# A change to a kernel

A Trainium2 kernel in raw Bass. Each change is traced through the code before it is run; then its result is given, and at the end why.

## The inputs

From the reference program:

~~~python
D_MODEL = 2048
BATCH = 1
SEQ = 256
DEPTH = 1
DEC_BATCH = 8
DEC_SEQ = 1
PAST_LEN = 256
PAGE_SIZE = 128
N_META = 16
SB_HEADS = 16
SB_HEAD_DIM = 64
D_ATTN = SB_HEADS * SB_HEAD_DIM
SB_SCALE = SB_HEAD_DIM ** -0.5
SB_BIAS_INIT = -7.0
Q_BLOCK = 128
D_CONV = D_MODEL // 2
CONV_WIDTH = 31
PEER_HEADS = 8
PEER_N_KEYS = 128
PEER_N_EXPERTS = PEER_N_KEYS * PEER_N_KEYS
PEER_QUERY_DIM = 256
PEER_HALF = PEER_QUERY_DIM // 2
PEER_TOPK = 16
PEER_TOKEN_CHUNK = 128
IN_COLS = 3 * D_ATTN + 2 * D_CONV + 2 * D_MODEL
SPLITS = (D_ATTN, 2 * D_ATTN, 3 * D_ATTN, 3 * D_ATTN + 2 * D_CONV, 3 * D_ATTN + 2 * D_CONV + D_MODEL)
RMS_EPS = 1e-6
LN_EPS = 1e-5
kernel_name = "hybrid_stickbreak_conformer_peer_step"
_drawn_inputs = setup_inputs
def setup_inputs(seed: int = 0) -> dict:
    key = jax.random.key(seed)
    ks = jax.random.split(key, 24)
    n_pages = PAST_LEN // PAGE_SIZE
    n_used = DEC_BATCH * n_pages
    n_pool = n_used + (n_used + 3) // 4
    f32 = jnp.float32
    def nrm(k, shape, scale):
        return jax.random.normal(k, shape, f32) * scale
    page_table = jax.random.permutation(ks[0], n_pool)[:n_used].reshape(DEC_BATCH, n_pages).astype(jnp.int32)
    return {
        'x_prompt': nrm(ks[1], (BATCH, SEQ, D_MODEL), 1.0),
        'x_sample': nrm(ks[2], (DEC_BATCH, DEC_SEQ, D_MODEL), 1.0),
        'cache_k': nrm(ks[3], (DEPTH, n_pool, PAGE_SIZE, SB_HEADS, SB_HEAD_DIM), 1.0),
        'cache_v': nrm(ks[4], (DEPTH, n_pool, PAGE_SIZE, SB_HEADS, SB_HEAD_DIM), 1.0),
        'state_conv': nrm(ks[5], (DEPTH, DEC_BATCH, CONV_WIDTH - 1, D_CONV), 0.5),
        'page_table': page_table,
        'meta_tokens': nrm(ks[6], (N_META, D_MODEL), 1.0),
        'norm_mix_g': 1.0 + nrm(ks[7], (DEPTH, D_MODEL), 0.02),
        'w_in': nrm(ks[8], (DEPTH, D_MODEL, IN_COLS), D_MODEL ** -0.5),
        'sb_bias': SB_BIAS_INIT + nrm(ks[22], (DEPTH, SB_HEADS), 0.1),
        'w_dw': nrm(ks[9], (DEPTH, CONV_WIDTH, D_CONV), CONV_WIDTH ** -0.5),
        'b_dw': nrm(ks[10], (DEPTH, D_CONV), 0.02),
        'conv_ln_g': 1.0 + nrm(ks[11], (DEPTH, D_CONV), 0.02),
        'conv_ln_b': nrm(ks[12], (DEPTH, D_CONV), 0.02),
        'w_branch_attn': nrm(ks[13], (DEPTH, D_ATTN, D_MODEL), D_ATTN ** -0.5),
        'w_branch_conv': nrm(ks[14], (DEPTH, D_CONV, D_MODEL), D_CONV ** -0.5),
        'w_out': nrm(ks[15], (DEPTH, D_MODEL, D_MODEL), D_MODEL ** -0.5),
        'norm_ffn_g': 1.0 + nrm(ks[16], (DEPTH, D_MODEL), 0.02),
        'w_query': nrm(ks[17], (DEPTH, D_MODEL, PEER_HEADS * PEER_QUERY_DIM), D_MODEL ** -0.5),
        'sub_keys': nrm(ks[18], (DEPTH, 2, PEER_N_KEYS, PEER_HALF), PEER_HALF ** -0.5),
        'expert_u': nrm(ks[19], (DEPTH, PEER_N_EXPERTS, D_MODEL), D_MODEL ** -0.5),
        'expert_v': nrm(ks[20], (DEPTH, PEER_N_EXPERTS, D_MODEL), 0.5 * PEER_HEADS ** -0.5),
        'norm_final_g': 1.0 + nrm(ks[21], (D_MODEL,), 0.02),
    }
def setup_inputs(seed=0):
    import zlib
    import numpy as np
    out = dict(_drawn_inputs(seed))
    spreads = {}
    factors = {'cache_k': 3.058,
     'cache_v': 2.873,
     'sb_bias': 8.0,
     'b_dw': 3.749,
     'conv_ln_g': 4.952,
     'conv_ln_b': 5.439,
     'w_branch_attn': 2.854,
     'norm_ffn_g': 4.301,
     'norm_final_g': 2.759}
    for name, (base, spread) in spreads.items():
        noise = np.random.default_rng([zlib.crc32(name.encode()), seed]).standard_normal(out[name].shape)
        drawn = base * np.exp(spread * noise) if base else spread * noise
        out[name] = __import__('jax').numpy.asarray(drawn.astype(out[name].dtype))
    for name, factor in factors.items():
        out[name] = (out[name] * factor).astype(out[name].dtype)
    return out
~~~

## The kernel

This version passes the check below. Parts that the changes do not touch are left out, as marked.

~~~python
from contextlib import ExitStack
import concourse.bass as bass
from concourse import mybir
F32 = mybir.dt.float32
F32R = mybir.dt.float32r
U32 = mybir.dt.uint32
I32 = mybir.dt.int32
ACT = mybir.ActivationFunctionType
ALU = mybir.AluOpType
AX_X = mybir.AxisListType.X
P = 128
D = 2048
KD = D // P
SEQ, DEC, META = 256, 8, 16
LIVE = SEQ + DEC
# ... lines 16 to 24 left out
NK = 128
RMS_EPS, LN_EPS = 1e-6, 1e-5
HALF = 8
QT = HALF // 2
RAW, SPLIT = 4, 4
# ... lines 30 to 41 left out
TG = sum(GROUPS)
TD = LIVE - TG
TT, RT = 3, 2
NEG_BIG = -3.0e38
MASKED = -1.0e30
def spread(ap, at, count):
    wide = ap.unsqueeze(at)
    shape = list(wide.shape)
    shape[at] = count
    return wide.broadcast_to(shape)
# ... lines 52 to 54 left out
def program(nc, ctx, weights, xT, gains, u_tiles, expert_v, v_rows, cache_k, cache_v, stateT, page_table, sb_bias,
          w_dwT, conv_vecs, sub_keysT, yT, kvT, conv_p, conv_s):
# ... lines 57 to 65 left out
    raw = place("raw", 0, [P, RAW, HALF, P])
    hi = [place(f"hi{s}", at["raw"] + 2048 * s, [P, QT, P], F32R) for s in range(SPLIT)]
    lo = [place(f"lo{s}", at["hi3"] + 2048 * s, [P, QT, P], F32R) for s in range(SPLIT)]
# ... lines 69 to 71 left out
    gain = place("gain", at["iota"], [P, 3, KD])
    bias = place("bias", at["gain"], [P, HEADS])
    eps = place("eps", at["bias"], [P, 2])
    pages = place("pages", at["eps"], [P, DEC * PAGES], I32)
# ... lines 76 to 96 left out
    X = 38400
    assert early <= X
    gates = place("gates", X, [P, 2 * KD, LIVE])
    h2 = [place("h2_hi", X, [P, KD, LIVE], F32R), place("h2_lo", X + 16896, [P, KD, LIVE], F32R)]
    Y = X + 33792
    x = place("x", Y, [P, KD, NT])
# ... lines 103 to 110 left out
    h = [place("h_hi", Z, [P, KD, NT], F32R), place("h_lo", Z + 17920, [P, KD, NT], F32R)]
# ... lines 112 to 117 left out
    sqs = place("sqs", Z + 17920, [P, KD, NT])
# ... lines 119 to 147 left out
    zeros = place("zeros", at["tri16_r"], [P, TD])
# ... lines 149 to 157 left out
    mx = [place("mx_hi", QK + 33792, [P, KD, LIVE], F32R), place("mx_lo", QK + 50688, [P, KD, LIVE], F32R)]
# ... lines 159 to 165 left out
    raw2 = [place("raw2_hi", QK, [P, KD, LIVE], F32R), place("raw2_lo", QK + 16896, [P, KD, LIVE], F32R)]
    W = place("W", Y, [P, NK, TD])
    wld = place("wld", at["W"], [P, 3, 4, TD])
    gacc = place("gacc", at["wld"], [P, len(GROUPS), HALF * P])
    gat2 = place("gat2", at["gacc"], [P, HALF * P])
# ... lines 171 to 195 left out
    SPARE_PAIR = spare // TD // 2
# ... lines 197 to 202 left out
    x2 = place("x2", X, [P, KD, LIVE])
    whl = [place(f"whl{s}", (at["scratch"], at["W"])[s], [P, 2, 2, TD], F32R) for s in range(2)]
    assert at["whl0"] <= at["chosen"] and 3 * (at["whl1"] - at["W"]) <= at["wld"] - at["W"]
    fin = place("fin", at["x2"], [P, 4, LIVE])
    fin_r = place("fin_r", at["fin"], [P, 4, LIVE])
    half_sum = place("half_sum", at["x2"], [P, HALF, LIVE])
    assert at["half_sum"] <= at["fin_r"]
    gat = [place(f"gat{b}", at["fin_r"] + 4096 * b, [P, HALF * P]) for b in range(2)]
    assert at["gat1"] <= Y
    gat.append(gat2)
    ps = ctx.enter_context(nc.psum_tensor("ps", [P, 8, 512], F32))
    u_dram = nc.dram_tensor("u_spill", [NK, P, TG], F32, kind="Internal").ap()
    u_rows = u_dram.rearrange("n p (t o) -> (n p t) o", o=1)
    w_dram = nc.dram_tensor("w_spill", [NK, P, TD], F32, kind="Internal").ap()
# ... lines 217 to 219 left out
    x2_dram = nc.dram_tensor("x2_spill", [P, KD, LIVE], F32, kind="Internal").ap()
    def sem(name):
        return ctx.enter_context(nc.semaphore(name))
    raw_in = [[sem(f"raw_in{s}_{r}") for r in range(2)] for s in range(RAW)]
    hi_done, lo_done, mm_done = sem("hi_done"), sem("lo_done"), sem("mm_done")
    tile_free = [sem("tile_free0"), sem("tile_free1")]
    vec_step = sem("vec_step")
    act_step = sem("act_step")
    steps = {"vec": 0, "act": 0}
    def vchain(ins):
        steps["vec"] += 1
        ins.then_inc(vec_step, 1)
    def vwait(dve):
        dve.wait_ge(vec_step, steps["vec"])
    a_halves = weights
    def load_half(sp, c, s, src):
        for r in range(2):
            sp.wait_ge(hi_done, 2 * c + r + 1)
            sp.wait_ge(lo_done, 2 * c + r + 1)
            sp.dma_start(raw[:, s, QT * r:QT * r + QT].rearrange("p a b -> p (a b)"),
                         src[:, QT * P * r:QT * P * (r + 1)]).then_inc(raw_in[s][r], 16)
    def raw_quarter(k):
        return raw[:, k // 2 % RAW, QT * (k % 2):QT * (k % 2) + QT]
    def split_hi(act, q0, k, turned=0):
        act.wait_ge(raw_in[k // 2 % RAW][k % 2], 2 * q0 + 16 * (k // (2 * RAW)) + 16)
        act.wait_ge(mm_done, q0 + k + 1 + turned)
        nc.scalar.copy(hi[k % SPLIT][:], raw_quarter(k)).then_inc(hi_done, 1)
    def split_lo(dve, q0, k, turned=0):
        dve.wait_ge(hi_done, q0 + k + 2 * RAW + 1)
        dve.wait_ge(mm_done, q0 + k + 1 + turned)
        nc.vector.tensor_tensor(lo[k % SPLIT][:], raw_quarter(k), hi[k % SPLIT][:].bitcast(F32),
                                ALU.subtract).then_inc(lo_done, 1)
    def tile_done(eng, i, b):
        eng.wait_ge(mm_done, 8 * i + 4 * b + 4 + SPLIT)
    def quarter_products(pe, q0, k, out, rhs, first, n, start, stop):
        pe.wait_ge(hi_done, q0 + k + 2 * RAW + 1)
        for j in range(QT):
            a = hi[k % SPLIT][:, j]
            pe.matmul(out, a, rhs[0][:, first + j, 0:n], start=start and j == 0, stop=False)
            pe.matmul(out, a, rhs[1][:, first + j, 0:n], start=False, stop=False)
        pe.wait_ge(lo_done, q0 + k + 2 * RAW + 1)
        for j in range(QT):
            m = pe.matmul(out, lo[k % SPLIT][:, j], rhs[0][:, first + j, 0:n], start=False,
                          stop=stop and j == QT - 1)
        m.then_inc(mm_done, 1)
    def pe_tile(pe, i, b, rhs, n, bank=None):
        for r in range(4):
            quarter_products(pe, 8 * i, 4 * b + r, ps[:, b if bank is None else bank, 0:n], rhs, QT * r, n,
                             r == 0, r == 3)
    def pe_pairs(pe, first, last, rhs, n):
        with pe.Fori(first, last) as i:
# ... lines 271 to 276 left out
    def act_pairs(act, first, last, even, odd):
        with act.Fori(first, last) as i:
# ... lines 279 to 283 left out
    sq_ready, sq_used, sum_ready, root_ready = sem("sq_ready"), sem("sq_used"), sem("sum_ready"), sem("root_ready")
    norm_ready, norm_hi, norm_lo = sem("norm_ready"), sem("norm_hi"), sem("norm_lo")
    CALL = (None, 0, KC, KC + KD)
    CALL_N = KD
# ... lines 288 to 293 left out
    def pe_sum(pe, total, call, tiles, n):
        pe.wait_ge(sq_used, call + tiles)
        pe.matmul(ps[:, 7, 0:n], ones[:], total[:, 0:n], start=True, stop=True).then_inc(sum_ready, 1)
    def act_root(act, rt, nth, dim, e, n, at_bank=7):
        act.wait_ge(sum_ready, nth)
        nc.scalar.activation(rt[:, 0:n], ps[:, at_bank, 0:n], ACT.Abs_reciprocal_sqrt, bias=eps[:, e:e + 1],
                             scale=1.0 / dim).then_inc(root_ready, 1)
    def dve_rstd(dve, n, rt, rs, tp, nth, dim, e, at_bank=7):
        dve.wait_ge(root_ready, nth)
        vchain(nc.vector.tensor_scalar(tp[:, 0:n], ps[:, at_bank, 0:n], 1.0 / dim, eps[:, e:e + 1], ALU.mult, ALU.add))
        vchain(nc.vector.scalar_tensor_tensor(out=rs[:, 0:n], in0=rt[:, 0:n], scalar=-0.5, in1=rt[:, 0:n],
                                              op0=ALU.mult, op1=ALU.mult))
        vwait(dve)
        vchain(nc.vector.tensor_tensor(rs[:, 0:n], rs[:, 0:n], tp[:, 0:n], ALU.mult))
        vwait(dve)
        vchain(nc.vector.scalar_tensor_tensor(out=rs[:, 0:n], in0=rs[:, 0:n], scalar=1.5, in1=rt[:, 0:n],
                                              op0=ALU.add, op1=ALU.mult))
        vwait(dve)
    def norm_scaled(src, slots, s, j, g, rs, n):
        nc.vector.scalar_tensor_tensor(out=slots[:, s, 0:n], in0=src[:, j, 0:n],
                                       scalar=gain[:, g, j:j + 1] if isinstance(j, int) else gain[:, g, bass.ds(j, 1)],
                                       in1=rs[:, 0:n], op0=ALU.mult, op1=ALU.mult).then_inc(norm_ready, 1)
# ... lines 316 to 322 left out
    def pe_tile_follow(pe, i, b, rhs, n, ready, count):
        for r in range(4):
            pe.wait_ge(ready, count + QT * (r + 1))
            quarter_products(pe, 8 * i, 4 * b + r, ps[:, b, 0:n], rhs, QT * r, n, r == 0, r == 3)
# ... lines 327 to 333 left out
    rows_ready, part_ready, out_done, kv_done = sem("rows_ready"), sem("part_ready"), sem("out_done"), sem("kv_done")
# ... lines 335 to 368 left out
        both = [fresh.pop(0)]
# ... lines 370 to 373 left out
    tap_at = {t: n for n, t in enumerate(t for part in tap_order for t in part)}
    rest = []
    for j in range(KC):
        left = [k for k in range(1, TAPS) if (j, k) not in tap_at]
        rest += [((m + 0.5) / len(left), j, k) for m, k in enumerate(left)]
    rest = [(j, k) for _, j, k in sorted(rest)]
    TAPS_DONE = len(tap_at)
    tap_at.update({t: TAPS_DONE + n for n, t in enumerate(rest)})
# ... lines 382 to 399 left out
    with nc.Block() as block:
        @block.sync
        def _(sp):
            def first_quarter(n):
                s, r = n // 2, n % 2
                sp.dma_start(raw[:, s, QT * r:QT * r + QT].rearrange("p a b -> p (a b)"),
                             a_halves[s][:, QT * P * r:QT * P * (r + 1)]).then_inc(raw_in[s][r], 16)
            sp.dma_start(gain[:], gains).then_inc(gain_in, 16)
            for c in range(4):
                sp.dma_start(x[:, QT * c:QT * c + QT], xT[:, QT * c:QT * c + QT]).then_inc(x_in[c], 16)
                first_quarter(c)
            for n in range(4, 2 * RAW):
# ... lines 412 to 415 left out
            def stream(first, last):
                with sp.Fori(first, last) as i:
                    for s in range(RAW):
# ... lines 419 to 432 left out
        def _(pool):
# ... lines 434 to 436 left out
            nc.gpsimd.memset(eps[:, 0:1], RMS_EPS).then_inc(fill0, 1)
            nc.gpsimd.memset(eps[:, 1:2], LN_EPS).then_inc(fill0, 1)
# ... lines 439 to 518 left out
        def _(act):
            act.sem_inc(hi_done, 2 * RAW)
            act.wait_ge(fill0, 3)
            nc.scalar.activation(root[:, 0:2], eps[:], ACT.Copy, scale=1.0)
# ... lines 523 to 525 left out
            for c in range(4):
                act.wait_ge(x_in[c], 16)
                for j in range(QT * c, QT * c + QT):
# ... lines 529 to 543 left out
            def zero_cells(m):
                act.wait_ge(zeros_made, 1)
                act.dma_start(w_dram[ZERO_N * m:ZERO_N * m + ZERO_N].rearrange("n p t -> p n t"),
                              spread(zeros[:], 1, ZERO_N)).then_inc(w_zeroed, 16)
# ... lines 548 to 581 left out
            for t in range(1, 2 * PAIR_Q):
                for k in range(4):
                    step = 4 * (t - 2) + k - LATER
                    split_hi(act, 8 * (t // 2), 4 * (t % 2) + AHEAD + k)
                    if step == 0:
                        act_root(act, root, 1, D, 0, NT)
# ... lines 588 to 668 left out
        def _(pe):
            pe.sem_inc(o_done, 1)
            pe.sem_inc(mm_done, SPLIT)
            pe.wait_ge(fill0, 3)
            for _ in range(5):
                pe.matmul(ps[:, 6, :].rearrange("p (a b) -> p a b", a=4), ones[:], spread(ones[:], 1, 4),
# ... lines 675 to 677 left out
            for r in range(4):
                quarter_products(pe, 8, r, ps[:, 2, 0:LIVE], h2, QT * r, LIVE, r == 0, r == 3)
                if r == LATER - 1:
                    pe.wait_ge(x_sum, 3)
                    for j in range(QT):
                        m = pe.matmul(ps[:, 7, 0:NT], ones[:], sqs[:, j, :], start=j == 0, stop=j == QT - 1)
                    m.then_inc(sum_ready, 1)
# ... lines 685 to 755 left out
            def outputs(g):
                pe.wait_ge(vn_ready, 2 * (g + 1))
                pe.wait_ge(a_ready, g + 1)
                for j in range(2):
                    mine = slice(2 * META * j, 2 * META * j + 2 * META)
                    pe.matmul(ps[:, 5 + j, 0:SEQ], vb[mine, j, :], e[mine, ZW:], start=True, stop=False,
                              skip_group_check=True)
                for j in range(2):
                    for r in range(2):
                        i = 2 * j + r
                        o = ps[HD * r:HD * r + HD, 5 + j, 0:SEQ]
                        pe.matmul(o, vn[:, 0, j, HD * r:HD * r + HD], main_of(e, i), start=False,
                                  stop=False, skip_group_check=True)
                        m = pe.matmul(o[:, P:256], vn[:, 1, j, HD * r:HD * r + HD], last_of(e, i),
                                      start=False, stop=True, skip_group_check=True)
# ... lines 771 to 818 left out
        def _(dve):
            dve.sem_inc(lo_done, 2 * RAW)
            dve.sem_inc(glu_done, 1)
            dve.wait_ge(gain_in, 16)
            for c in range(4):
                dve.wait_ge(x_in[c], 16)
                for j in range(QT * c, QT * c + QT):
                    dve.wait_ge(raw_h_hi, j + 1)
                    nc.vector.scalar_tensor_tensor(out=h2[1][:, j, :], in0=x[:, j, 0:LIVE], scalar=gain[:, 0, j:j + 1],
                                                   in1=h2[0][:, j, :].bitcast(F32), op0=ALU.mult,
# ... lines 829 to 831 left out
            def q_out(t):
                tile_done(dve, t // 2, t % 2)
                bank = t if t < 4 else t % 2
                nc.vector.scalar_tensor_tensor(out=qkv[:, t, 0:LIVE], in0=ps[:, bank, 0:LIVE], scalar=HD ** -0.5,
                                               in1=rstd[:, 0:LIVE], op0=ALU.mult, op1=ALU.mult)\
                    .then_inc(tile_free[t % 2], 1)
            def add_squares(into, more, squares, sums):
# ... lines 839 to 841 left out
                nc.vector.tensor_tensor(sqs[:, into:into + QT, :], sqs[:, into:into + QT, :],
                                        sqs[:, more:more + QT, :], ALU.add).then_inc(x_sum, 1)
            for k in range(4):
                split_lo(dve, 0, AHEAD + k)
                j = KD - 4 + k
                nc.vector.tensor_tensor(sqs[:, j, :], x[:, j, :], x[:, j, :], ALU.mult).then_inc(x_sq_dve, 1)
            add_squares(0, QT, 2 * QT, 0)
            for t in range(1, 2 * PAIR_Q):
                for k in range(4):
                    step = 4 * (t - 2) + k - LATER
                    split_lo(dve, 8 * (t // 2), 4 * (t % 2) + AHEAD + k)
                    if t == 1 and k == 1:
                        dve.wait_ge(x_sq_dve, 4)
                        add_squares(2 * QT, 3 * QT, 3 * QT, 0)
                    if t == 1 and k == 2:
                        add_squares(0, 2 * QT, 3 * QT, 2)
                    if step == 0:
                        dve_rstd(dve, NT, root, rstd, tmp, 1, D, 0)
# ... lines 860 to 875 left out
            vchain(nc.vector.tensor_copy(page_f[:], pages[:]))
            vwait(dve)
            nc.vector.tensor_scalar(rows[:], page_f[:], float(P), part[:, 0:1], ALU.mult,
# ... lines 879 to 889 left out
            def page_products(b, g):
# ... lines 891 to 894 left out
                nc.vector.tensor_tensor(prod[:], ring[:, 2 * (b % 2) + g, :], qb[b % 2][:], ALU.mult)\
# ... lines 896 to 900 left out
            def page_heads():
                dve.wait_ge(page_used, 2 * NP)
                nc.vector.tensor_tensor(vm[:].rearrange("p (h d) -> p h d", h=HEADS),
                                        ps[:, 2:4, :].rearrange("p a (h d) -> p (a h) d", d=HD),
                                        spread(mk16[:], 2, HD), ALU.mult).then_inc(vm_ready, 1)
            def glu_out(c):
# ... lines 907 to 909 left out
                nc.vector.tensor_tensor(cv[:, c, PADC + META:], ps[:, 1, 0:SEQ], sg[:, 0:SEQ], ALU.mult)\
                    .then_inc(conv_done, 1)
                nc.vector.tensor_tensor(cv[:, c, PADC:PADC + META], ps[:, 1, LIVE:NT], sg[:, LIVE:NT], ALU.mult)\
                    .then_inc(conv_done, 1)
                nc.vector.tensor_tensor(stn[:, c, :], ps[:, 1, SEQ:LIVE], sg[:, SEQ:LIVE], ALU.mult)\
# ... lines 915 to 918 left out
            def first_tap(c):
                nc.vector.tensor_scalar(yc[:, c, 0:SEQ], cv[:, c, META:META + SEQ], dw[:, c, 0:1],
                                        cvec[:, 0, c:c + 1], ALU.mult, ALU.add).then_inc(tap_done, 1)
            def tap(j, k):
                return nc.vector.scalar_tensor_tensor(out=yc[:, j, 0:SEQ], in0=cv[:, j, k + META:k + META + SEQ],
                                                      scalar=dw[:, j, k:k + 1], in1=yc[:, j, 0:SEQ],
                                                      op0=ALU.mult, op1=ALU.add)
# ... lines 926 to 934 left out
            for i in range(PAIR_K, PAIR_GLU):
                b = i - PAIR_K
                for k in range(8):
# ... lines 938 to 943 left out
                    if i == PAIR_SOFT and k == 2:
                        dve.wait_ge(zd_done, NP)
                        vchain(nc.vector.tensor_tensor(zd[:], zd[:], spread(spread(bias[:], 1, PAGES), 1, DEC),
                                                       ALU.add))
                        vwait(dve)
# ... lines 949 to 953 left out
                    if i == PAIR_SOFT + 1 and k == 4:
# ... lines 955 to 959 left out
                        vchain(nc.vector.tensor_tensor(bm4[:], bias[0:GH * META].rearrange("p (g i) -> p g i", i=GH),
                                                       spread(m16[:], 1, NG), ALU.mult))
                        vwait(dve)
                        vchain(nc.vector.tensor_reduce(bm[:], bm4[:], AX_X, ALU.add))
# ... lines 964 to 969 left out
                    if i > PAIR_V:
                        for j, tp in tap_order[i - 1 - PAIR_V][2 * k:2 * k + 2]:
                            early_tap(j, tp)
# ... lines 973 to 982 left out
            def state_conv(js):
                for j in js:
                    old = st[:, DEC * PADC * j:DEC * PADC * (j + 1)].rearrange("p (b t) -> p b t", t=PADC)
                    vchain(nc.vector.tensor_tensor(stp[:], old, spread(dw[:, j, 0:PADC], 1, DEC), ALU.mult))
                    vwait(dve)
                    vchain(nc.vector.tensor_reduce(yc[:, j, SEQ:LIVE], stp[:], AX_X, ALU.add))
                    vwait(dve)
            def state_newest():
                dve.sem_inc(st_free, 1)
                for j in range(KC):
                    vchain(nc.vector.scalar_tensor_tensor(out=yc[:, j, SEQ:LIVE], in0=stn[:, j, :],
                                                          scalar=dw[:, j, PADC:TAPS], in1=yc[:, j, SEQ:LIVE],
                                                          op0=ALU.mult, op1=ALU.add))
                vwait(dve)
                vchain(nc.vector.tensor_tensor(yc[:, :, SEQ:LIVE], yc[:, :, SEQ:LIVE], spread(cvec[:, 0, :], 2, DEC),
# ... lines 998 to 1004 left out
            def mask_z(g):
                for n, c in ((GH, z[:, 0:1024].rearrange("p (i c) -> p i c", i=GH)[:, :, 0:P]),
                             (2 * GH, z[:, 1024:ZW].rearrange("p (i c) -> p i c", i=GH))):
                    dve.wait_ge(z_kept, 2 * GH * g + n)
                    nc.vector.tensor_tensor(c, c, spread(pen[:], 1, GH), ALU.add).then_inc(z_masked, 1)
# ... lines 1010 to 1105 left out
    def mid_sync(sp):
        sp.dma_start(x[:], xT).then_inc(x_back, 16)
        def stream(first, last):
            with sp.Fori(first, last) as i:
                for s in range(RAW):
# ... lines 1111 to 1115 left out
        sp.wait_ge(x2_done, KD)
        sp.dma_start(x2_dram, x[:, :, 0:LIVE]).then_inc(spill_done, 16)
        stream(PAIR_OUT + 1, PAIR_QRY)
        for s in range(RAW):
            load_half(sp, 4 * PAIR_QRY + s, s, u_tiles[s])
        sp.wait_ge(spill_done, 16)
    def mid_gpsimd(pool):
# ... lines 1123 to 1130 left out
        pool.wait_ge(sum_ready, 2)
        nc.gpsimd.memset(acc2[:], 0.0).then_inc(acc_zero, 1)
        pool.wait_ge(acc_zero, 1)
        with pool.Fori(0, KD // 2) as i:
# ... lines 1135 to 1139 left out
    def mid_scalar(act):
# ... lines 1141 to 1184 left out
        nc.scalar.activation(root2[:, 0:2], eps[:], ACT.Abs_reciprocal_sqrt)
        four(split_hi, act, PAIR_OUT, 0)
        split_hi(act, 8 * PAIR_OUT, 4 + AHEAD)
        act_root(act, root2, 3, D, 0, LIVE)
# ... lines 1189 to 1199 left out
    def mid_tensor(pe):
        def branch_tile(i, b, rhs):
            for r in range(4):
                quarter_products(pe, 8 * i, 4 * b + r, ps[:, 2 * b + r // 2, 0:LIVE], rhs,
                                 QT * (r % 2), LIVE, r % 2 == 0, r % 2 == 1)
# ... lines 1205 to 1236 left out
        pe_sum(pe, acc2, CALL[2], KD, LIVE)
        def query_tile(i, b, at=3):
            pe.wait_ge(tile_free[b], i + 1)
            for r in range(4):
                if r == at:
                    scores(i if b else i - 1, 1 - b)
                quarter_products(pe, 8 * i, 4 * b + r, ps[:, b, 0:LIVE], raw2, QT * r, LIVE, r == 0, r == 3)
# ... lines 1244 to 1248 left out
        pe.wait_ge(norm_lo, CALL_N + KD)
        pe.wait_ge(tile_free[0], PAIR_QRY + 1)
        for r in range(4):
            if r == 2:
                scores(PAIR_QRY - 1, 1)
            quarter_products(pe, 8 * PAIR_QRY, r, ps[:, 0, 0:LIVE], h2, QT * r, LIVE, r == 0, r == 3)
# ... lines 1255 to 1259 left out
    def mid_vector(dve):
        for m in range(32):
# ... lines 1262 to 1265 left out
            if 4 <= m < 8:
                for j in (2 * (m - 4), 2 * (m - 4) + 1):
                    nc.vector.scalar_tensor_tensor(out=yc[:, j, :], in0=ps[:, 6, 0:LIVE], scalar=-1.0 / DC,
                                                   in1=yc[:, j, :], op0=ALU.mult, op1=ALU.add)\
                        .then_inc(cen_done, 1)
            if m == 13:
                dve_rstd(dve, LIVE, root2, rstd2, tmp2, 2, DC, 1)
            if 14 <= m < 18:
                for j in (2 * (m - 14), 2 * (m - 14) + 1):
                    nc.vector.tensor_tensor(yc[:, j, :], yc[:, j, :], rstd2[:], ALU.mult).then_inc(nrm_done, 1)
# ... lines 1276 to 1280 left out
            if m % 4 == 3:
# ... lines 1282 to 1284 left out
                nc.vector.tensor_tensor(gates[:, 2 * n:2 * n + 2, :], gates[:, 2 * n:2 * n + 2, :],
                                        ps[:, 2 * b:2 * b + 2, 0:LIVE], ALU.mult).then_inc(tile_free[b], 1)
        dve.wait_ge(sig_done, 2 * KD // SIG)
        dve.wait_ge(tile_free[0], PAIR_CV + 1)
        dve.wait_ge(tile_free[1], PAIR_CV + 1)
        with dve.Fori(PAIR_CV, PAIR_BR) as i:
            for b in range(2):
# ... lines 1292 to 1294 left out
                nc.vector.tensor_tensor(t2[:], gates[:, bass.ds(2 * n + KD, 2), :], ps[:, 2 * b:2 * b + 2, 0:LIVE],
                                        ALU.mult).then_inc(t1_done, 1)
# ... lines 1297 to 1305 left out
        with dve.Fori(PAIR_BR, PAIR_OUT) as i:
            for b in range(2):
# ... lines 1308 to 1316 left out
                nc.vector.scalar_tensor_tensor(out=raw2[1][:, t, :], in0=x[:, t, 0:LIVE],
                                               scalar=gain[:, 1, bass.ds(t, 1)],
                                               in1=raw2[0][:, t, :].bitcast(F32), op0=ALU.mult,
                                               op1=ALU.subtract).then_inc(raw2_lo, 1)
        dve.sem_inc(sc_done, 2)
        def query_out(i, b):
            tile_done(dve, i, b)
            head = i - PAIR_OUT if isinstance(i, int) else bass.ds(i - PAIR_OUT, 1)
            nc.vector.tensor_tensor(qdec[:, b, head, :], ps[:, b, SEQ:LIVE],
                                    rstd2[:, SEQ:LIVE] if isinstance(i, int) else rstd2[:, SEQ:LIVE].unsqueeze(1),
                                    ALU.mult).then_inc(dec_query, 1)
            nc.vector.tensor_tensor(qry[:, b, 0:SEQ], ps[:, b, 0:SEQ], rstd2[:, 0:SEQ], ALU.mult)\
# ... lines 1329 to 1336 left out
        dve_rstd(dve, LIVE, root2, rstd2, tmp2, 3, D, 0)
# ... lines 1338 to 1370 left out
    gw_made, gacc_zero = sem("gw_made"), sem("gacc_zero")
    x2_in, whi_done, wlo_done, acc_done = sem("x2_in"), sem("whi_done"), sem("wlo_done"), sem("acc_done")
    y_done, acc_hi, acc_lo = sem("y_done"), sem("acc_hi"), sem("acc_lo")
    fin_sq, fin_gain, half_total = sem("fin_sq"), sem("fin_gain"), sem("half_total")
    PAIR_H = PAIR_QRY + DEC_PAIRS
    PAIR_R = PAIR_H + PH * HEAD_SPLITS // 8
    BATCH = 1
    BATCHES = PH // BATCH
    PAIR_S = [PAIR_H + HEAD_SPLITS * BATCH * (b + 1) // 8 for b in range(BATCHES)]
    SOFT = 5
    CELLS = 16 * PH * PK
    CHUNKS = NK // 4
    PAIR_W = PAIR_U - 10
    UP_CHUNKS = 3 * (PAIR_U - 1 - PAIR_W) + 1
    DROWS = PH * DEC
    rows_zero = sem("rows_zero")
# ... lines 1387 to 1392 stand in the diff
    SECOND = FIRST + GROUPS[0] // 4
    G_FIRST = [sum(GROUPS[:g]) for g in range(len(GROUPS))]
    def group_of(j):
        return max(g for g in range(len(GROUPS)) if j >= G_FIRST[g])
    THREE = 4 * (LATE - FIRST)
    def row_slot(n):
        return n % 2 if n < THREE else (n - THREE) % 3
    def slot_uses(n):
        return n // 2 if n < THREE else (n - THREE) // 3 + (THREE // 2 if row_slot(n) < 2 else 0)
    assert HEAD_SPLITS % 4 == 0 and PAIR_S[-1] == PAIR_R and PAIR_R + 5 - PAIR_QRY <= SPARE_PAIR
    def bank(j):
        return (j + 2) % 8
    def gather_rows(n):
        q, m = (n - TG) // 3, (n - TG) % 3
        j = n if n < TG else GROUPS[0] + 2 * q + m if m < 2 else q
        index = gidx[:, 1 + n // TG, j:j + 1]
        nc.gpsimd.indirect_dma_start(gat[row_slot(n)][:], None, v_rows,
                                     bass.IndirectOffsetOnAxis(ap=index, axis=0)).then_inc(gat_in[row_slot(n)], 16)
    def halves(eng, w_part, split, between, after_pass):
        def half(p, i, k, last=2):
            c = NK * p + 8 * i + k
            turned = isinstance(i, int) and (p, i, k) in ((0, NK // 8 - 1, 7), (1, 0, 1))
            for r in range(last):
                split(eng, C0 * 2 + 2 * (c - k), 2 * k + AHEAD + r, int(turned and r == 0))
# ... lines 1417 to 1419 left out
        for p in range(2):
            if p == 0:
# ... lines 1422 to 1424 left out
                for first, last in ((FIRST, SECOND), (SECOND, LATE)):
                    between(0, None, None)
                    with eng.Fori(first, last) as i:
# ... lines 1428 to 1449 left out
    def experts_sync(sp):
# ... lines 1451 to 1455 left out
        def u_tiles_in(first, last):
            with sp.Fori(first, last) as i:
                for s in range(RAW):
# ... lines 1459 to 1463 left out
        for s in range(RAW):
# ... lines 1465 to 1477 left out
        for g, n in enumerate(GROUPS):
# ... lines 1479 to 1484 left out
        with sp.Fori(PAIR_W, PAIR_U - 1) as i:
            for s in range(RAW):
# ... lines 1487 to 1494 left out
        for s in range(RAW):
# ... lines 1496 to 1502 left out
        for s in range(RAW):
            load_half(sp, C0 + s, s, expert_v[0, s])
# ... lines 1505 to 1510 left out
        def stream(first, last):
            with sp.Fori(first, last) as i:
                for s in range(RAW):
                    load_half(sp, C0 + 4 * i + s, s, expert_v[0, 4 * i + s])
        load_half(sp, C0 + RAW, 0, expert_v[0, RAW])
        spill(PAIR_U - 1, 1)
        for s in range(1, RAW):
            load_half(sp, C0 + RAW + s, s, expert_v[0, RAW + s])
        sp.wait_ge(w_mul, UP_CHUNKS + 4)
        cells_in(UP_CHUNKS + 1, 1)
        stream(2, 3)
        sp.dma_start(x2[:, 0], x2_dram[:, 0]).then_inc(x2_in, 16)
        sp.dma_start(x2[:, KD - 1], x2_dram[:, KD - 1]).then_inc(x2_in, 16)
        for first, last in ((1, CHUNKS - UP_CHUNKS - 1), (CHUNKS - UP_CHUNKS - 1, NK // 8 - 1)):
            with sp.Fori(first, last) as i:
                for h in range(2):
                    for s in range(RAW):
                        load_half(sp, C0 + 8 * i + 4 * h + 4 + s, s, expert_v[0, 8 * i + 4 * h + 4 + s])
                        if first == 1 and h == 1 and s == 0:
                            sp.wait_ge(w_mul, UP_CHUNKS + i + 4)
                            cells_in(UP_CHUNKS + i + 1, 1)
                sp.dma_start(x2[:, bass.ds(i, 1)], x2_dram[:, bass.ds(i, 1)]).then_inc(x2_in, 16)
        stream(NK // 4 - 1, NK // 4)
# ... lines 1534 to 1543 stand in the diff
        nc.gpsimd.memset(gacc[:], 0.0).then_inc(gacc_zero, 1)
        pool.sem_inc(gat_used, 1)
        for b in range(2):
            pool.sem_inc(u_out[b], 1)
        def add_cells(hd, t, k):
            n = P if t == 0 else TD - P
            nc.gpsimd.indirect_dma_start(w_cells, bass.IndirectOffsetOnAxis(ap=widx[0:n, t, hd, k:k + 1], axis=0),
                                         chosen[0:n, 2, t, hd, k:k + 1], None, compute_op=ALU.add)\
                .then_inc(w_added[t], 16)
        for hd in range(PH):
            if hd % BATCH == 0:
                pool.wait_ge(soft, SOFT * (hd // BATCH + 1))
                pool.wait_ge(widx_made, RT * (hd // BATCH + 1))
            for t in range(RT):
                if hd:
                    pool.wait_ge(w_added[t], 16 * PK * hd)
                for k in range(PK):
# ... lines 1561 to 1568 left out
        for j in range(GROUPS[0]):
            pool.wait_ge(mm_done, 2 * C0 + SPLIT + 3 * j)
            gather_u(j)
        words = 0
        for n in range(TG):
            if n >= 2:
                while words < min(2 * n + 5, GROUPS[1]):
                    pool.wait_ge(mm_done, 2 * C0 + SPLIT + 3 * GROUPS[0] + 2 * words)
# ... lines 1577 to 1581 left out
        for n in range(TG, 2 * TG):
            pool.wait_ge(gat_used, n - 1)
            gather_rows(n)
            if n == TG + 2:
                pool.wait_ge(mm_done, 2 * C0 + 2 * NK + SPLIT)
                nc.gpsimd.memset(gacc[:], 0.0).then_inc(gacc_zero, 1)
    def experts_scalar(act):
        def gelu(i, b):
            n = 2 * (i - PAIR_QRY) + b
            nc.scalar.activation(W[:, bass.ds(n, 1), :], ps[:, b:b + 1, 0:TD], ACT.Gelu_apprx_tanh)
            act.wait_ge(u_out[b], 16 * (i - PAIR_QRY) + 1)
            act.sem_inc(act_go, 1)
            nc.scalar.activation(ust[b][:], ps[:, b, TD:LIVE], ACT.Gelu_apprx_tanh).then_inc(tile_free[b], 1)
        def w_part(c, p, i, k):
            if p == 0:
                act.wait_ge(w_mul, CHUNKS + 3 if isinstance(i, int) and i else UP_CHUNKS + 3)
            act.wait_ge(mm_done, 2 * C0 + 2 * c)
            nc.scalar.copy(whl[k // 2 % 2][:, :, 0], W[:, chunk(i, k), :]).then_inc(whi_done, 2)
# ... lines 1600 to 1610 left out
        def up_pairs(first, last):
            act_pairs(act, first, last, lambda i: gelu(i, 0), lambda i: gelu(i, 1))
# ... lines 1613 to 1622 left out
        def after_pass(p, r):
            if p == 0:
                for m in (2 * r + 1, 2 * r):
                    act.wait_ge(mm_done, 2 * C0 + 2 * NK + SPLIT - 2 * (1 - r))
                    if m % 2 == 0:
                        act.wait_ge(acc_hi, m + 1)
                    nc.scalar.copy(half_sum[:, 2 * m:2 * m + 2, :],
                                   ps[:, bank(2 * m):bank(2 * m) + 2, TD:TD + LIVE]).then_inc(acc_lo, 1)
        def scaled(j):
            nc.scalar.activation(x2[:, j, :], x2[:, j, :], ACT.Copy, scale=gain[:, 2, j:j + 1]).then_inc(fin_gain, 1)
        def between(p, i, k):
            if p == 1 and isinstance(i, int) and i == LATE:
                act.wait_ge(acc_done, k // 2 + 1)
                nc.scalar.square(half_sum[:, k, :], x2[:, k, :]).then_inc(fin_sq, 1)
# ... lines 1637 to 1640 left out
        nc.scalar.activation(gw[:, 0:2], eps[:], ACT.Abs_reciprocal_sqrt)
        act.wait_ge(half_total, 2)
        for m in range(4):
            act.wait_ge(acc_done, 4 + m + 1)
            nc.scalar.square(half_sum[:, 2 * m:2 * m + 2, :], x2[:, HALF + 2 * m:HALF + 2 * m + 2, :]).then_inc(fin_sq, 1)
        act_root(act, fin_r[:, 0], 4, D, 0, LIVE, bank(0))
        act.wait_ge(fin_sq, HALF + 4)
        for j in range(HALF, KD):
            scaled(j)
    def experts_vector(dve):
# ... lines 1651 to 1661 left out
        def top16(rows, tiles, scores, out, q0, base):
# ... lines 1663 to 1684 left out
            step(nc.vector.tensor_tensor(c, spread(top1[rows, ts, 0, :], 3, PK), spread(top1[rows, ts, 1, :], 2, PK),
# ... lines 1686 to 1709 left out
            for q in range(2):
                lo_next(q0)
                after()
                ranks = spread(spread(iota[rows, 0:PK], 1, PK), 1, tiles)
                step(nc.vector.tensor_tensor(m, spread(pabf[rows, q, ts], 3, PK), ranks, ALU.is_equal))
                lo_next(q0)
                after()
                step(nc.vector.tensor_tensor(m, m, spread(idx1f[rows, ts, q, :], 2, PK), ALU.mult))
# ... lines 1718 to 1724 left out
        def soft_first(b):
# ... lines 1726 to 1728 left out
            nc.vector.tensor_tensor(w, w, spread(top, 3, PK), ALU.subtract).then_inc(soft, 1)
        def soft_second(b):
# ... lines 1731 to 1736 left out
            nc.vector.tensor_tensor(w, w, spread(back, 3, PK), ALU.mult).then_inc(soft, 1)
        def cells_of(b):
            heads = slice(BATCH * b, BATCH * b + BATCH)
            first, second = (chosen[:, q, 0:RT, heads] for q in range(2))
# ... lines 1741 to 1744 left out
            nc.vector.tensor_scalar(wsum[:], second, float(P), None, ALU.mult).then_inc(cell_step, 1)
            dve.wait_ge(cell_step, 2 * b + 1)
            nc.vector.tensor_tensor(wsum[:], wsum[:], first, ALU.add).then_inc(cell_step, 1)
            dve.wait_ge(cell_step, 2 * b + 2)
            for t in range(RT):
                nc.vector.tensor_scalar(widx[:, t, heads], wsum[:, t], float(TD),
                                        part[:, 0:1] if t == 0 else poff[:, 2:3], ALU.mult,
# ... lines 1752 to 1782 left out
        def sel_from_choices():
            nc.vector.tensor_scalar(poff[:, 0:1], part[:, 0:1], float(TG - DEC - P), None, ALU.add).then_inc(sel_made, 1)
            nc.vector.tensor_tensor(mod8.rearrange("p (h t) -> p h t", t=DEC),
                                    ident[:].rearrange("p (h t) -> p h t", t=DEC),
                                    spread(iota[:, 0:DEC], 1, P // DEC), ALU.mult).then_inc(sel_seen, 1)
# ... lines 1788 to 1792 left out
            first, second = (chosen[:, q, 1:3].rearrange("p t h k -> p t (h k)") for q in range(2))
            nc.vector.scalar_tensor_tensor(out=gsel[:, 1], in0=first, scalar=float(NK), in1=second,
                                           op0=ALU.mult, op1=ALU.add).then_inc(sel_made, 1)
            nc.vector.scalar_tensor_tensor(out=gsel[:, 0], in0=second, scalar=float(P), in1=first,
                                           op0=ALU.mult, op1=ALU.add).then_inc(sel_seen, 1)
            dve.wait_ge(sel_seen, 3)
            dve.wait_ge(sel_made, 2)
            for t in range(2):
                nc.vector.tensor_scalar(gsel[:, 0, t], gsel[:, 0, t], float(TG), poff[:, t:t + 1],
                                        ALU.mult, ALU.add).then_inc(sel_made, 1)
            for g, n in enumerate(GROUPS):
                nc.vector.tensor_reduce(same[:, G_FIRST[g]:G_FIRST[g] + n], ident[:].rearrange("p (r t) -> p t r", t=n),
                                        AX_X, ALU.add)
        def idx_from_sel():
            dve.wait_ge(sel_in, 16 * sum(P // n for n in GROUPS))
            nc.vector.tensor_copy(gidx[:, 0], gch[:, 0]).then_inc(idx_made, 1)
            for p in range(2):
                nc.vector.tensor_scalar(gidx[:, 1 + p], gch[:, 1], 2.0, float(p), ALU.mult,
                                        ALU.add).then_inc(idx_made, 1)
        def times_up(m, h, nth):
            dve.wait_ge(w_in[h], 16 * nth + 16)
            wv = W[:, bass.ds(4 * m, 4), :]
            nc.vector.tensor_tensor(wv, wv, wld[:, h], ALU.mult).then_inc(w_mul, 1)
        def w_part(c, p, i, k):
            dve.wait_ge(whi_done, c + 1)
            dve.wait_ge(mm_done, 2 * C0 + 2 * c)
            parts = whl[k // 2 % 2]
            nc.vector.tensor_tensor(parts[:, :, 1], W[:, chunk(i, k), :], parts[:, :, 0].bitcast(F32),
                                    ALU.subtract).then_inc(wlo_done, 2)
        def add_rows(g, n, j, b, nth):
            dve.wait_ge(gat_in[b], 16 * nth + 16)
            dve.wait_ge(gat_used, n + 1)
            nc.vector.scalar_tensor_tensor(out=gacc[:, g], in0=gat[b][:], scalar=gw[:, bass.ds(j, 1)],
                                           in1=gacc[:, g], op0=ALU.mult, op1=ALU.add).then_inc(gat_used, 1)
        def weigh_rows(g):
            rows_of = slice(G_FIRST[g], G_FIRST[g] + GROUPS[g])
            dve.wait_ge(gu_in[g], 16 * GROUPS[g])
            nc.vector.tensor_tensor(gw[:, rows_of], gu[:, rows_of], gch[:, 2, rows_of], ALU.mult).then_inc(gw_made, 1)
            dve.wait_ge(gw_made, g + 1)
        weighed_groups = [0]
        def between(p, i, k):
# ... lines 1834 to 1850 left out
            if p == 1 and static and i == 0 and k % 2:
# ... lines 1852 to 1854 left out
                nc.vector.tensor_tensor(x2[:, a:a + 2, :], x2[:, a:a + 2, :], half_sum[:, a:a + 2, :],
# ... lines 1856 to 1862 left out
                         row_slot(TG + m), i + slot_uses(TG + m))
            if p == 1 and static and i == LATE + 1 and k % 4 == 0:
                dve.wait_ge(fin_sq, HALF)
                t = slice(LIVE // 2 * (k // 4), LIVE // 2 * (k // 4 + 1))
                nc.vector.tensor_reduce(total[:, t], half_sum[:, :, t].rearrange("p j t -> p t j"), AX_X, ALU.add)\
                    .then_inc(half_total, 1)
        def after_pass(p, r):
            if p == 0:
                dve.wait_ge(x2_in, 16 * KD)
            def hi_part(m):
                a = HALF * p + 2 * m
                nc.vector.tensor_tensor(x2[:, a:a + 2, 0:TD], x2[:, a:a + 2, 0:TD], ps[:, bank(2 * m):bank(2 * m) + 2, 0:TD],
                                        ALU.add).then_inc(acc_hi, 1)
            def lo_part(m):
                a = HALF * p + 2 * m
                dve.wait_ge(acc_hi, a // 2 + 1)
# ... lines 1879 to 1884 stand in the diff
                dve.wait_ge(acc_lo, m + 1)
            hi_part(m + 1)
            if p == 1:
                lo_part(m)
                lo_part(m + 1)
        LAST = BATCHES - 1
        for k in range(8):
            split_lo(dve, 8 * PAIR_R, AHEAD + k)
            if k == 0:
                soft_first(LAST)
            if k == 4:
                soft_second(LAST)
            if k == 5:
                cells_of(LAST)
            if k == 6:
                sel_from_choices()
        def lo_pairs(first, last):
            with dve.Fori(first, last) as i:
                for k in range(8):
                    split_lo(dve, 8 * i, AHEAD + k)
        lo_pairs(PAIR_R + 1, PAIR_R + 6)
        idx_from_sel()
        lo_pairs(PAIR_R + 6, PAIR_W)
        dve.sem_inc(w_mul, 3)
        def weighed(i, h):
            if h == 0:
                for b in range(2):
                    dve.wait_ge(tile_free[b], i + 1)
            times_up(3 * (i - PAIR_W) + h, h, i - PAIR_W)
        with dve.Fori(PAIR_W, PAIR_U - 1) as i:
            for k in range(8):
                split_lo(dve, 8 * i, AHEAD + k)
                if k in (1, 3, 5):
                    weighed(i, k // 2)
        for k in range(8):
            split_lo(dve, 8 * (PAIR_U - 1), AHEAD + k)
            if k == 1:
# ... lines 1922 to 1932 stand in the diff
        pe_pairs(pe, PAIR_QRY + 1, PAIR_U, h2, LIVE)
        def row_sums(j, g):
            t = G_FIRST[g]
            pe.matmul(ps[:, bank(j), 2 * TD + t:2 * TD + t + GROUPS[g]], gacc[:, g, P * j:P * j + P],
                      same[:, t:t + GROUPS[g]], start=False, stop=True, skip_group_check=True)
        def f(c, k, r, start, stop, again=False, group=None):
            pe.wait_ge(wlo_done, c + 1)
            pe.wait_ge(hi_done, 2 * C0 + 2 * c + r + 2 * RAW + 1)
            a, b = hi[(2 * k + r) % SPLIT], lo[(2 * k + r) % SPLIT]
            for j in range(QT):
                if again and j % 2 == 0:
                    pe.wait_ge(acc_hi, (QT * r + j) // 2 + 1)
                    pe.wait_ge(acc_lo, 2 * r + 2)
                if isinstance(c, int) and c == 0 and r == 1 and j >= 2:
                    pe.wait_ge(tile_free[j - 2], PAIR_U + 1)
                pe.matmul(ps[:, bank(QT * r + j), 0:2 * TD], a[:, j], whl[k // 2 % 2][:, k % 2].rearrange("p a n -> p (a n)"),
                          start=start, stop=False, skip_group_check=True)
                if group is not None:
                    row_sums(QT * r + j, group)
            pe.wait_ge(lo_done, 2 * C0 + 2 * c + r + 2 * RAW + 1)
            for j in range(QT):
# ... lines 1954 to 1959 stand in the diff
            for k, r in in_order if p == 0 else turned_first + in_order[4:]:
                f(NK * p + k, k, r, k == 0, False, p == 1 and k == 0)
            with pe.Fori(1, NK // 4 - 1) as i:
                for k, r in in_order:
                    f(NK * p + 4 * i + k, k, r, False, False)
# ... lines 1965 to 1972 stand in the diff
        for j in range(HALF):
            pe.wait_ge(fin_sq, HALF + j // 2 + 1)
            m = pe.matmul(ps[:, bank(0), 0:LIVE], ones[:], half_sum[:, j, :], start=False, stop=j == HALF - 1)
        m.then_inc(sum_ready, 1)
    with nc.Block() as block:
        @block.sync
        def _(sp):
            mid_sync(sp)
            experts_sync(sp)
        @block.gpsimd
        def _(pool):
            mid_gpsimd(pool)
            experts_gpsimd(pool)
        @block.scalar
        def _(act):
            mid_scalar(act)
# ... lines 1989 to 1997 left out
def build(nc, arrays):
# ... lines 1999 to 2003 left out
    outs = {"yT": (P, KD, LIVE), "kvT": (2 * DA, NT), "conv_p": (DC, TAPS - 1), "conv_s": (P, KC, DEC, TAPS - 1)}
# ... lines 2005 to 2010 left out
def kernel(**inputs):
# ... lines 2012 to 2014 left out
    def tiles(w):
        k, c = w.shape
        return w.reshape(k // (HALF * P), HALF, P, c // P, P).transpose(3, 0, 2, 1, 4)
# ... lines 2018 to 2030 left out
    u = a["expert_u"][0].reshape(NK, NK, 2, HALF, P).transpose(1, 2, 4, 3, 0)
    arrays = {
        "weights": weights.reshape(-1, P, HALF * P),
        "xT": columns(tokens).transpose(0, 2, 1),
        "gains": columns(np.stack([a["norm_mix_g"][0], a["norm_ffn_g"][0], a["norm_final_g"]])),
        "u_tiles": u.reshape(-1, P, HALF * P),
# ... lines 2037 to 2050 left out
    y = np.transpose(r["yT"], (2, 1, 0)).reshape(LIVE, D)
# ... lines 2052 to 2057 left out
~~~

## The check

Each version is built for the chip and then run in the instruction-level simulator with its race detector on. The run must end, and the outputs must be finite and agree with the reference within bounds. A version can fail by a data race, a semaphore race, a deadlock, NaN or inf, wrong values, a read of memory that it has not written, or a refusal by the build. The simulator fills memory that was never written with NaN and refuses most reads of bytes that still belong to an earlier tile.

## Change 1, to the kernel above

~~~diff
--- before.py
+++ after.py
@@ -1387,6 +1387,7 @@
     SEL = 16 * (2 + 2 * PH)
     C0 = 4 * PAIR_U
     LATE = NK // 8 - 4
+    OUT_TILES = [(0, 1), (1, 2), (3, 3), (6, 4), (10, 4), (14, 2)]
     FIRST = 4
     LATE_ADDS = [(0, 2, 4, 6), (0, 2, 4, 6), (0, 2, 4, 6), (0, 2, 3, 4)]
     assert CHUNKS - UP_CHUNKS == FIRST and 4 * (LATE - FIRST + 4) == TG and 3 * (NK // 8) == TG and GROUPS == (16, 32)
@@ -1534,10 +1535,10 @@
         with sp.Fori(0, NK // 4) as i:
             for s in range(RAW):
                 load_half(sp, C0 + NK + 4 * i + s, s, expert_v[1, 4 * i + s])
-        for q in range(4):
+        for q, (first, n) in enumerate(OUT_TILES):
             sp.wait_ge(y_done, q + 1)
-            sp.dma_start(yT[:, 4 * q:4 * q + 4], x2[:, 4 * q:4 * q + 4, :]).then_inc(out_done, 16)
-        sp.wait_ge(out_done, 64)
+            sp.dma_start(yT[:, first:first + n], x2[:, first:first + n, :]).then_inc(out_done, 16)
+        sp.wait_ge(out_done, 16 * len(OUT_TILES))
     def experts_gpsimd(pool):
         pool.wait_ge(w_zeroed, 16 * NK // ZERO_N)
         nc.gpsimd.memset(chosen[:, :, 2], 0.0).then_inc(rows_zero, 1)
@@ -1879,6 +1880,12 @@
                 nc.vector.tensor_tensor(x2[:, a:a + 2, :], x2[:, a:a + 2, :],
                                         ps[:, bank(2 * m):bank(2 * m) + 2, TD:TD + LIVE], ALU.add).then_inc(acc_done, 1)
             m = 2 * r
+            if p == 1 and r == 1:
+                for m in (2, 3):
+                    dve.wait_ge(mm_done, 2 * C0 + 4 * NK + SPLIT - (3 - m))
+                    hi_part(m)
+                    lo_part(m)
+                return
             dve.wait_ge(mm_done, 2 * C0 + 2 * NK * (p + 1) + SPLIT - 2 * (1 - r))
             hi_part(m)
             if p == 0:
@@ -1922,11 +1929,20 @@
                 weighed(PAIR_U - 1, 0)
         w_part(0, 0, 0, 0)
         halves(dve, w_part, split_lo, between, after_pass)
-        dve_rstd(dve, LIVE, fin_r[:, 0], fin_r[:, 1], fin_r[:, 2], 4, D, 0, bank(0))
-        for q in range(4):
-            dve.wait_ge(fin_gain, HALF if q < 2 else KD if q == 3 else KD - 4)
-            nc.vector.tensor_tensor(x2[:, 4 * q:4 * q + 4, :], x2[:, 4 * q:4 * q + 4, :],
-                                    spread(fin_r[:, 1], 1, 4), ALU.mult).then_inc(y_done, 1)
+        rt, rs, tp = fin_r[:, 0], fin_r[:, 1], fin_r[:, 2]
+        dve.wait_ge(sum_ready, 4)
+        vchain(nc.vector.tensor_scalar(tp, ps[:, bank(0), 0:LIVE], 1.0 / D, eps[:, 0:1], ALU.mult, ALU.add))
+        dve.wait_ge(root_ready, 4)
+        vchain(nc.vector.scalar_tensor_tensor(out=rs, in0=rt, scalar=-0.5, in1=rt, op0=ALU.mult, op1=ALU.mult))
+        vwait(dve)
+        vchain(nc.vector.tensor_tensor(rs, rs, tp, ALU.mult))
+        vwait(dve)
+        vchain(nc.vector.scalar_tensor_tensor(out=rs, in0=rs, scalar=1.5, in1=rt, op0=ALU.add, op1=ALU.mult))
+        vwait(dve)
+        for first, n in OUT_TILES:
+            dve.wait_ge(fin_gain, max(HALF, first + n))
+            nc.vector.tensor_tensor(x2[:, first:first + n, :], x2[:, first:first + n, :],
+                                    spread(rs, 1, n), ALU.mult).then_inc(y_done, 1)
     def experts_tensor(pe):
         pe.wait_ge(tile_free[1], PAIR_QRY + 1)
         pe_tile(pe, PAIR_QRY, 1, h2, LIVE)
@@ -1954,6 +1970,22 @@
                 m = pe.matmul(ps[:, bank(QT * r + j), 0:TD], b[:, j], whl[k // 2 % 2][:, k % 2, 0], start=False, stop=stop,
                               skip_group_check=True)
             m.then_inc(mm_done, 1)
+        def by_pairs(c):
+            for j0 in (0, 2):
+                for k in (2, 3):
+                    pe.wait_ge(wlo_done, c + k + 1)
+                    pe.wait_ge(hi_done, 2 * C0 + 2 * (c + k) + 1 + 2 * RAW + 1)
+                    for j in (j0, j0 + 1):
+                        pe.matmul(ps[:, bank(QT + j), 0:2 * TD], hi[(2 * k + 1) % SPLIT][:, j],
+                                  whl[k // 2 % 2][:, k % 2].rearrange("p a n -> p (a n)"), start=False, stop=False,
+                                  skip_group_check=True)
+                        row_sums(QT + j, k - 2)
+                for k in (2, 3):
+                    pe.wait_ge(lo_done, 2 * C0 + 2 * (c + k) + 1 + 2 * RAW + 1)
+                    for j in (j0, j0 + 1):
+                        m = pe.matmul(ps[:, bank(QT + j), 0:TD], lo[(2 * k + 1) % SPLIT][:, j],
+                                      whl[k // 2 % 2][:, k % 2, 0], start=False, stop=k == 3, skip_group_check=True)
+                m.then_inc(mm_done, 1)
         in_order = [(k, r) for k in range(4) for r in range(2)]
         turned_first, turned_last = [(0, 0), (1, 0), (0, 1), (1, 1)], [(2, 0), (3, 0), (2, 1), (3, 1)]
         for p in range(2):
@@ -1965,8 +1997,9 @@
             for k, r in in_order[0:4]:
                 f(NK * p + NK - 4 + k, k, r, False, False)
             pe.wait_ge(gat_used, TG * (p + 1) + 1)
-            for k, r in turned_last:
+            for k, r in turned_last if p == 0 else turned_last[0:2]:
                 f(NK * p + NK - 4 + k, k, r, False, k == 3, group=k - 2)
+        by_pairs(2 * NK - 4)
         pe.wait_ge(half_total, 2)
         pe.wait_ge(acc_done, 5)
         pe.matmul(ps[:, bank(0), 0:LIVE], ones[:], total[:], start=True, stop=False)
~~~

### Trace

1. The hunks, in order.
- Hunk 1 adds `OUT_TILES`, six ranges of `x2` columns: 0, 1-2, 3-5, 6-9, 10-13, 14-15.
- Hunk 2: the sync queue issues six stores to `yT`, waiting on `y_done` for q+1, then `out_done` for 96.
- Hunk 3: VectorE's `after_pass(1, 1)` runs `hi_part(m)`, `lo_part(m)` for m = 2, 3 with separate `mm_done` waits; it touches `x2`, `bank(4)` to `bank(7)`, `acc_hi`, `acc_done`.
- Hunk 4 writes out `dve_rstd`, with the PSUM read of `bank(0)` behind `sum_ready` and `root_ready` waited on later; the final scaling follows `OUT_TILES`.
- Hunk 5 adds `by_pairs`: matmuls into `bank(QT + j)`, waits on `wlo_done`, `hi_done`, `lo_done`, two increments of `mm_done`.
- Hunk 6 drops (2,1), (3,1) for p = 1 and calls `by_pairs(2 * NK - 4)`.

2. Stores. The ranges sum to 1+2+3+4+4+2 = 16 = `KD`, with no gap or overlap. `y_done` is raised once per range by VectorE, so wait q+1 matches range q. All six DMAs share `out_done`, but the only wait is for the full 6 × 16 = 96, which needs every engine's share.

3. `fin_gain` waits. `max(HALF, first + n)` gives 8, 8, 8, 10, 14, 16. ScalarE's tail runs `for j in range(HALF, KD): scaled(j)`, so column j is increment j+1, given that the first eight increments are columns 0-7. Those calls stand in lines left out; the old wait of `HALF` for columns 0-7 agrees with that count. Range 6-9 needs column 9, count 10; range 10-13 needs 14; range 14-15 needs 16. Each wait covers the last column of its range.

4. `by_pairs` counts. c = 252, so k = 2 is chunk 254 and k = 3 is chunk 255. `f(c, k, r=1)` waited `hi_done` for `2*C0 + 2*c + r + 2*RAW + 1`; `by_pairs` has `2 * C0 + 2 * (c + k) + 1 + 2 * RAW + 1`, the same value, and likewise for `lo_done` and `wlo_done`. Slots are `(2k+1) % 4` = 1 and 3, as in `f`. Quarter numbers are 2·C0+509 and 2·C0+511.

Can the wait for quarter 511's split come before an increment it needs? `split_hi` waits `mm_done >= q0 + k + 1`, which is 2·C0+512 for quarter 511. `mm_done` starts at `SPLIT` = 4; the calls for chunks up to 253 number 2·C0+508, and (2,0), (3,0) add two, giving 2·C0+514 before `by_pairs` starts. The wait is met and no cycle forms. No later quarter refills slots 1 or 3.

5. Accumulation in `by_pairs`. For j0 = 0 the banks are `bank(4)` = 6 and `bank(5)` = 7; for j0 = 2, `bank(6)` = 0 and `bank(7)` = 1. Every bank receives hi for k = 2, 3, lo for k = 2, 3, and `row_sums` for groups 0 and 1, all with `start=False`, so the set of terms equals that of the two removed `f` calls. `gacc` is covered by `pe.wait_ge(gat_used, TG * (p + 1) + 1)` earlier on the same engine. `mm_done` reaches 2·C0+515 after j0 = 0 and 2·C0+516 = `2*C0 + 4*NK + SPLIT` after j0 = 2, the old total. The increment rides on the last matmul, and matmuls complete in program order.

6. Hunk 3. For m = 2 the wait is total − 1 = 2·C0+515; `hi_part(2)` reads `ps[:, bank(4):bank(4) + 2]` = banks 6, 7, finished at that count. TensorE is then writing banks 0 and 1, which are different banks. For m = 3 the wait is the total and the read is banks 0, 1. With p = 1, `acc_hi` stands at 6 after r = 0; `hi_part(2)` makes 7 and `lo_part(2)` has a = 12, waiting `a // 2 + 1` = 7; m = 3 gives 8 and 8. `acc_done` still rises in the order m = 2, 3, so ScalarE's waits for `4 + m + 1` name the same columns. The closing matmuls into `bank(0)` = 2 wait `acc_done >= 5`, raised by `lo_part(0)`, the last reader of banks 2, 3. This hunk is ordered.

7. Hunk 4, the PSUM read. Does anything keep VectorE and ScalarE apart on bank 2? The removed call began with `dve.wait_ge(root_ready, nth)` and only then read `ps[:, at_bank, 0:n]`. `root_ready` is raised on completion of the activation in `act_root`, so ScalarE's read had finished first.

In the new code TensorE ends the sum with `m.then_inc(sum_ready, 1)`, taking it to 4. Two engines wait for that same value:
- ScalarE, `act_root(act, fin_r[:, 0], 4, D, 0, LIVE, bank(0))`: `act.wait_ge(sum_ready, nth)`, then the activation reads `ps[:, 2, 0:264]`.
- VectorE: `dve.wait_ge(sum_ready, 4)`, then `tensor_scalar(tp, ps[:, bank(0), 0:LIVE], ...)` reads `ps[:, 2, 0:264]`.

Both cover all 128 partitions, hence all four quadrants. `dve.wait_ge(root_ready, 4)` comes after the `tensor_scalar`, so it orders only the later instructions. ScalarE waits on nothing of VectorE's here: `vec_step` is waited on by VectorE alone. Both engines have already finished their earlier work, since the sum depends on ScalarE's last square, which depends on VectorE's last `acc_done`; both stand idle at the wait and are released by one increment.

The Trainium skill, "PSUM — Partial Sum Buffer", states that two different engines on one bank and quadrant at the same time raise `PSUM_COLLISION`, that a ScalarE read against a VectorE read counts, and that colliding readers mostly get wrong data. These two reads are an unordered pair in bank 2: a bank conflict.

8. The rest of hunk 4. `rt` is read after `root_ready >= 4`. `tp` and `rs` are written by the first two instructions, and `vwait` precedes the product; each later step has its `vwait`, including the one before `spread(rs, 1, n)`. `tp` = `fin_r[:, 2]` is now written while ScalarE writes `fin_r[:, 0]`, which are separate bytes. `assert at["half_sum"] <= at["fin_r"]` was evaluated with the end of `fin_r`, so an overlap of `half_sum` with `tp` is not excluded by it; the last readers of `half_sum` are the closing matmuls, complete at `sum_ready` = 4, which precedes the write. Operands are legal: one PSUM tensor input, a fp32 pointer scalar, an SBUF output.

9. Weighing. Counts, coverage, accumulation and the evacuation order close in steps 2 to 6 and 8, so no deadlock, unwritten read or missing term is expected. The one fault is in step 7: no semaphore orders the VectorE and ScalarE reads of bank 2 on any schedule, and both start from the same increment. The forecast is a data race reported as a PSUM bank conflict at the final norm; the remaining doubt is whether the race detector reports a read against a read.

Verdict before the run: it fails with a data race (chance of passing: 17 in 100).

### Result

The version failed with a data race.

~~~text
PsumBankConflict: PSUM bank conflict (core 0): Activation READ(ps) and the earlier DVE READ(ps) both use PSUM bank 2, partitions 0-31, and nothing orders them: the earlier instruction is DVE instruction #2877 and engine Activation is only synchronized with DVE instructions through #2876.
Prior Instruction I-19771 : DVE TensorScalarPtr wait:S[sum_ready]>=4 out=[dt.float32@fin_r_158_set+528:[[1056, 128], [1, 264]]] in=[dt.float32@ps_set+1024:[[4096, 128], [1, 264]], 0.00048828125, dt.float32@eps_63_set:[[2, 128], [1, 1]]] op0=AluOpType.mult reverse0=False op1=AluOpType.add reverse1=False apply_transpose=False is_tensor_scalar_addr=False is_scalar_tensor_tensor=False is_tensor_tensor_scan=False negate_second_output=False  update:S[vec_step]++1
Current Instruction I-13362 : ACT Activation wait:S[sum_ready]>=4 out=[dt.float32@fin_r_158_set:[[1056, 128], [1, 264]]] in=[dt.float32@ps_set+1024:[[4096, 128], [1, 264]], dt.float32@eps_63_set:[[2, 128], [1, 1]], 0.00048828125, 0] func=ActivationFunctionType.Abs_reciprocal_sqrt  update:S[root_ready]++1
~~~

## Why change 1 failed

Another version passed the same check. Against the failing version:

~~~diff
--- before.py
+++ after.py
@@ -1929,20 +1929,11 @@
                 weighed(PAIR_U - 1, 0)
         w_part(0, 0, 0, 0)
         halves(dve, w_part, split_lo, between, after_pass)
-        rt, rs, tp = fin_r[:, 0], fin_r[:, 1], fin_r[:, 2]
-        dve.wait_ge(sum_ready, 4)
-        vchain(nc.vector.tensor_scalar(tp, ps[:, bank(0), 0:LIVE], 1.0 / D, eps[:, 0:1], ALU.mult, ALU.add))
-        dve.wait_ge(root_ready, 4)
-        vchain(nc.vector.scalar_tensor_tensor(out=rs, in0=rt, scalar=-0.5, in1=rt, op0=ALU.mult, op1=ALU.mult))
-        vwait(dve)
-        vchain(nc.vector.tensor_tensor(rs, rs, tp, ALU.mult))
-        vwait(dve)
-        vchain(nc.vector.scalar_tensor_tensor(out=rs, in0=rs, scalar=1.5, in1=rt, op0=ALU.add, op1=ALU.mult))
-        vwait(dve)
+        dve_rstd(dve, LIVE, fin_r[:, 0], fin_r[:, 1], fin_r[:, 2], 4, D, 0, bank(0))
         for first, n in OUT_TILES:
             dve.wait_ge(fin_gain, max(HALF, first + n))
             nc.vector.tensor_tensor(x2[:, first:first + n, :], x2[:, first:first + n, :],
-                                    spread(rs, 1, n), ALU.mult).then_inc(y_done, 1)
+                                    spread(fin_r[:, 1], 1, n), ALU.mult).then_inc(y_done, 1)
     def experts_tensor(pe):
         pe.wait_ge(tile_free[1], PAIR_QRY + 1)
         pe_tile(pe, PAIR_QRY, 1, h2, LIVE)
~~~

The message names two reads of `ps_set+1024`, which is 2 × 512, so `bank(0)` = bank 2, 264 columns on 128 partitions. I-19771 is VectorE's `tensor_scalar(tp, ps[:, bank(0), 0:LIVE], ...)`; I-13362 is the activation in `act_root(act, fin_r[:, 0], 4, D, 0, LIVE, bank(0))`. Both wait only for `sum_ready >= 4`, raised by TensorE's last sum matmul, so one increment releases both. The change put `dve.wait_ge(root_ready, 4)` after the PSUM read, and ScalarE does not wait on `vec_step`, so neither read is ordered behind the other.

The deciding rule is in the Trainium skill, "PSUM — Partial Sum Buffer": two engines must not access one bank and 32-partition quadrant at once, read against read included. The message applies the same rule.

Both reads also stand in the passing kernel. There `dve_rstd` opens with `dve.wait_ge(root_ready, nth)`, and `root_ready` is raised on completion of the activation, so ScalarE's read has ended first. The passing version restores that call, which cures the fault by giving a real order.

A chip would be harmed too when the reads overlap in time: the page reports `PSUM_COLLISION` and mostly wrong data for colliding readers (not run for this kernel).

The trace in hindsight. Step 7 decided it, naming both reads of bank 2, the shared wait on `sum_ready` and the moved `root_ready` wait. Among the points that rested on left-out lines are step 3's first eight `fin_gain` increments, step 4's "No later quarter refills slots 1 or 3", step 6's count of four `acc_done` increments before `lo_part(0)`, and step 8's reading of `at["fin_r"]` as an end address. The result settles step 9's doubt: the detector reports a read against a read. The passing version keeps `by_pairs`, `OUT_TILES` and the split evacuation, so steps 2 to 6 hold in the simulator. The trace named no second fault.

To carry over. When a wait is moved later so that VectorE starts a PSUM read sooner, list every engine that touches that bank and quadrant, readers included, and check that a semaphore still orders each pair. Two readers waiting on the same producer count are not ordered with each other.
